# A change to a kernel

A Trainium2 kernel in Tile. Each change is traced through the code before it is run; then its result is given, and at the end why.

## The inputs

From the reference program:

~~~python
D_MODEL = 1024
BATCH = 1
SEQ = 1024
DEPTH = 2
PE_DIM = 256
EPS = 1e-6
NEG = -1e30
F32 = jnp.float32
CHUNK = 128
RET_HEADS = 4
RET_DK = 128
RET_DV = 256
ML_HEADS = 4
ML_DK = 128
ML_DV = 256
ML_CONV = 4
ML_F_BIAS_LO = 3.0
ML_F_BIAS_HI = 6.0
AB_SIZES = (RET_HEADS * RET_DK, RET_HEADS * RET_DK, RET_HEADS * RET_DV, RET_HEADS * RET_DV,
            ML_HEADS * ML_DK, ML_HEADS * ML_DK, ML_HEADS * ML_DV, ML_HEADS, ML_HEADS,
            ML_HEADS * ML_DV, ML_HEADS * ML_DV)
AB_IN = sum(AB_SIZES)
AB_MIX = RET_HEADS * RET_DV + ML_HEADS * ML_DV
NSA_HEADS = 16
NSA_GROUPS = 4
NSA_HPG = NSA_HEADS // NSA_GROUPS
NSA_DH = 64
CMP_STRIDE = 16
CMP_LEN = 2 * CMP_STRIDE
CMP_HIDDEN = 128
SEL_BLOCK = 64
SEL_TOPN = 4
WINDOW = 512
Q_BLOCK = 64
NSA_W = NSA_HEADS * NSA_DH
NSA_KV = NSA_GROUPS * NSA_DH
S5_GROUPS = 32
S5_GROUP_CH = 16
S5_STATE = 64
S5_WIDTH = S5_GROUPS * S5_GROUP_CH
CD_IN = sum(CD_SIZES)
CD_MIX = NSA_W + S5_WIDTH
~~~

The reference program's inputs, by name, type and shape:

~~~text
x: float32 [1, 1024, 1024]
p: float32 [2, 1, 1024, 256]
norm_pre: float32 [2, 1024]
norm_post: float32 [2, 1024]
pe_proj: float32 [2, 256, 1024]
pe_gate: float32 [2, 1024, 1024]
ab_w_in: float32 [1, 1024, 7176]
ret_norm: float32 [1, 1024]
ml_conv_w: float32 [1, 4, 1024]
ml_conv_b: float32 [1, 1024]
ml_gate_b: float32 [1, 8]
ml_norm: float32 [1, 1024]
ab_w_out: float32 [1, 2048, 1024]
cd_w_in: float32 [1, 1024, 4656]
cmp_pos_k: float32 [1, 32, 64]
cmp_pos_v: float32 [1, 32, 64]
cmp_w1_k: float32 [1, 2048, 128]
cmp_w2_k: float32 [1, 128, 64]
cmp_w1_v: float32 [1, 2048, 128]
cmp_w2_v: float32 [1, 128, 64]
s5_a_re: float32 [1, 32, 64]
s5_a_im: float32 [1, 32, 64]
s5_log_dt: float32 [1, 32]
s5_b_re: float32 [1, 32, 64, 16]
s5_b_im: float32 [1, 32, 64, 16]
s5_c_re: float32 [1, 32, 16, 64]
s5_c_im: float32 [1, 32, 16, 64]
s5_d: float32 [1, 512]
s5_w_glu: float32 [1, 512, 1024]
cd_w_out: float32 [1, 1536, 1024]
~~~

## The kernel

This version passes the check below. Parts that the changes do not touch are left out, as marked.

~~~python
from contextlib import ExitStack
import numpy as np
import concourse.bass as bass
import concourse.tile as tile
from concourse import mybir
import concourse._compat as _compat
def _quiet(msg, *args, **kwargs):
    pass
_compat.warn_once_per_call_stack = _quiet
_compat.log.warn_once_per_call_stack = _quiet
FT = mybir.dt.float32
FR = mybir.dt.float32r
AF = mybir.ActivationFunctionType
OP = mybir.AluOpType
AX = mybir.AxisListType
PSUM = bass.MemoryType.PSUM
DRAM = bass.MemoryType.DRAM
S = 1024
D = 1024
NT = 8
NEG = -1e30
EPS = 1e-6
def shape_constants():
# ... lines 24 to 27 left out
    sc = 128 ** -0.5
# ... lines 29 to 44 left out
    tt = 128 * np.arange(8)[None, :, None] + q[:, :, None]
# ... lines 46 to 71 left out
    lay, off = {}, 0
# ... lines 73 to 77 left out
def body(tc, A, out, dbg=None):
    nc = tc.nc
    v, s, g, t = nc.vector, nc.scalar, nc.gpsimd, nc.tensor
    ctx = ExitStack()
    def pool(name, bufs=1, **k):
        return ctx.enter_context(tc.tile_pool(name=name, bufs=bufs, **k))
    cst = pool("cst")
    dram = pool("dram", space=DRAM)
    wraw = pool("wraw", 3)
    wsp = pool("wsp", 6)
    sm = pool("sm", 4)
    px_ = ExitStack()
    psA = px_.enter_context(tc.tile_pool(name="psA", bufs=3, space=PSUM))
    psB = px_.enter_context(tc.tile_pool(name="psB", bufs=5, space=PSUM))
# ... lines 92 to 97 left out
    ident = C("ident")
# ... lines 99 to 102 left out
    def row_ap(ap, n, p=128):
        return bass.AP(tensor=ap.tensor, offset=ap.offset, ap=[[0, p], [1, n]])
    def mm(o, l, r, start, stop, **k):
        t.matmul(o, l, r, start=start, stop=stop, **k)
    def load_w(w, segs, kt0, nk=2, gain=None, wp=None):
        n = sum(b for _, b in segs)
        raw = wraw.tile([128, 2, 512], FT, name="raw", tag="raw")
# ... lines 110 to 114 left out
        wp = wp or wsp
        hi = wp.tile([128, 2, 512], FR, name="whi", tag="whi")
        lo = wp.tile([128, 2, 512], FR, name="wlo", tag="wlo")
# ... lines 118 to 126 left out
    def chunk(w, segs, nkt=8, kt0=0, gain=None):
        return [load_w(w, segs, kt0 + 2 * k, 2, gain) for k in range(nkt // 2)]
    def proj_tok(ps, uT, i, ck, n, c0=0, nkt=8, start=True, stop=True):
        uh, ul = uT
        for k in range(nkt):
            wh, wl = ck[k // 2]
            wh, wl = wh[:, k % 2, c0:c0 + n], wl[:, k % 2, c0:c0 + n]
            a, b = uh(k, i), ul(k, i)
            mm(ps, a, wh, start and k == 0, False)
            mm(ps, a, wl, False, False)
            mm(ps, b, wh, False, stop and k == nkt - 1)
    def proj_col(ps, uT, half, ck, c0, m=128, nkt=8):
# ... lines 139 to 146 left out
    def act_tiles(p, name):
        hi = [p.tile([128, 8, 512], FR, name=f"{name}h{i}") for i in range(2)]
        lo = [p.tile([128, 8, 512], FR, name=f"{name}l{i}") for i in range(2)]
# ... lines 150 to 156 left out
    def transpose_split(x, i, hi, lo, nk=8, off=None):
        for k4 in range(0, nk, 4):
            ps = psB.tile([128, 512], FT, name="trp", tag="psB")
            for k in range(4):
                t.transpose(ps[:, k * 128:(k + 1) * 128], x[:, (k4 + k) * 128:(k4 + k + 1) * 128], ident)
            ps3 = ps.rearrange("p (k n) -> p k n", k=4)
            if off is None:
                h_, l_ = hi[:, k4:k4 + 4, :], lo[:, k4:k4 + 4, :]
            else:
                h_, l_ = hi[:, k4:k4 + 4, off:off + 128], lo[:, k4:k4 + 4, off:off + 128]
            s.activation(h_, ps3, AF.Copy)
            v.tensor_tensor(l_, ps3, h_.bitcast(FT), op=OP.subtract)
    def rstd_of(ms, n, scale, name):
        a = sm.tile([128, n], FT, name=name + "a", tag=name + "a")
        v.tensor_scalar(a, ms, scale, EPS, op0=OP.mult, op1=OP.add)
        b = sm.tile([128, n], FT, name=name + "b", tag=name + "b")
        g.tensor_tensor(b, a, mhalf[:, :n], op=OP.pow)
        return b
    mixR = dram.tile([S, 1024], FT, name="mixR")
    mixM = dram.tile([S, 1024], FT, name="mixM")
    yD = dram.tile([S, D], FT, name="yD")
# ... lines 178 to 182 left out
    vD = dram.tile([S, 8, 2, 64], FT, name="vD")
    akD = dram.tile([64, S], FT, name="akD")
    zD = dram.tile([S, S], FT, name="zD")
    mixN = dram.tile([S, S], FT, name="mixN")
    mixS = dram.tile([128, 8, 512], FT, name="mixS")
    rho = cst.tile([128, 32], FT, name="rho")
    hD = [dram.tile([S, D], FT, name=f"hD{i}") for i in range(3)]
# ... lines 190 to 197 stand in the diff
    for i in range(NT):
        xt = p2.tile([128, D], FT, name="xt", tag="q")
        nc.scalar.dma_start(xt, xin[i * 128:(i + 1) * 128, :])
        u = p2.tile([128, D], FT, name="u", tag="k")
        ms = sm.tile([128, 1], FT, name="ms", tag="ms")
        s.activation(u, xt, AF.Square, accum_out=ms)
        r = rstd_of(ms, 1, 1.0 / D, "rs")
        v.scalar_tensor_tensor(u, xt, r, g0, op0=OP.mult, op1=OP.mult)
        transpose_split(u, i, uhi[i // 4], ulo[i // 4], off=(i % 4) * 128)
    dx = p2.tile([128, 4, 256], FT, name="dx", tag="oo").rearrange("p a b -> p (a b)")
    nc.scalar.dma_start(dx, A["consts"][:, NC0:NC0 + 1024])
    gL = [float((1.0 - 2.0 ** (-5.0 - h)) ** 128) for h in range(4)]
    def gate_z(z_ps, dst):
        th = sm.tile([128, 256], FT, name="th", tag="th")
        s.activation(th, z_ps, AF.Tanh, scale=0.5)
        v.scalar_tensor_tensor(dst, th, 1.0, z_ps, op0=OP.add, op1=OP.mult)
    def head_out(y, z, mv, rr, dst, col, c4):
        for c in range(4):
            v.tensor_scalar(y[:, c, :], y[:, c, :], mv[:, c, 0:1], rr[:, c:c + 1], op0=OP.subtract, op1=OP.mult)
        v.tensor_tensor(y, y, z, op=OP.mult)
        nc.sync.dma_start(dst[c4 * 128:(c4 + 4) * 128, col:col + 256].rearrange("(c p) e -> p c e", p=128), y)
    def retention_head(h):
        cA = chunk(W0, [(h * 128, 128), (512 + h * 128, 128)])
        qx = p2.tile([128, S], FT, name="qx", tag="q")
        kT = p2.tile([128, S], FT, name="kT", tag="k")
        xi = dx[:, 512 + h * 128:512 + (h + 1) * 128]
        for m in range(2):
            for half in range(2):
                ps = psA.tile([128, 512], FT, name="pj", tag="psA")
                proj_col(ps, uT, half, cA, m * 128)
                hs = slice(half * 512, (half + 1) * 512)
# ... lines 229 to 244 left out
        for c4 in range(0, NT, 4):
# ... lines 246 to 253 left out
            mv = sm.tile([128, 4, 2], FT, name="mv", tag="mv")
            for cc in range(4):
                c = c4 + cc
                cs = slice(c * 128, (c + 1) * 128)
                sp = psB.tile([128, 512], FT, name="scp", tag="psB")
                mm(sp[:, :128], kT[:, cs], qx[:, cs], True, True)
                sc = p2.tile([128, 128], FT, name="sc", tag="sc", bufs=3)
                v.tensor_tensor(sc, sp[:, :128], dx[:, h * 128:(h + 1) * 128], op=OP.mult)
                vc = vv[c // 4][:, cc, :256]
                yp = psB.tile([128, 512], FT, name="yp", tag="psB")
                mm(yp[:, :256], sc, vc, True, state is None)
                if state is not None:
                    mm(yp[:, :256], qx[:, cs], state[:, :256], False, True)
                s.activation(y[:, cc, :], yp[:, :256], AF.Copy)
                v.bn_stats(st[:, cc, :], y[:, cc, :])
                v.bn_aggr(mv[:, cc, :], st[:, cc, :])
                if c < NT - 1:
                    kp = psB.tile([128, 512], FT, name="kvp", tag="psB")
                    mm(kp[:, :256], kz[:, cc, :], vc, True, True)
                    ns = p2.tile([128, 257], FT, name="state", tag="state")
                    if state is None:
                        s.activation(ns[:, :256], kp[:, :256], AF.Copy)
                    else:
                        v.scalar_tensor_tensor(ns[:, :256], state[:, :256], gL[h], kp[:, :256],
                                               op0=OP.mult, op1=OP.add)
# ... lines 279 to 289 stand in the diff
    def mlstm_gates(ga):
        f = ga[:, :, 4:8]
        gn = p2.tile([128, 8, 36], FT, name="gn", tag="gn", bufs=1)
        g.memset(gn, 0.0)
        ab = sm.tile([128, 8, 4], FT, name="ab", tag="ab", bufs=1)
        v.scalar_tensor_tensor(ab, f, -1.0, f, op0=OP.mult, op1=OP.min)
        s.activation(ab, ab, AF.Exp)
        s.activation(ab, ab, AF.Ln, bias=1.0)
        v.scalar_tensor_tensor(gn[:, :, 32:36], f, 0.0, ab, op0=OP.min, op1=OP.subtract)
        v.tensor_copy(gn[:, :, 0:4], ga[:, :, 0:4])
        bc = p2.tile([128, S], FT, name="bc", tag="q")
        rt = p2.tile([128, S], FT, name="rt", tag="k")
        me = p2.tile([36, S], FT, name="me", tag="me", bufs=1)
        mr, er = me[0:4, :], me[32:36, :]
        one = p2.tile([36, 128], FT, name="one", tag="one", bufs=1)
        v.memset(one, 1.0)
        g.memset(rt, 0.0)
        for c4 in range(0, NT, 4):
            ps = psB.tile([128, 512], FT, name="gtp", tag="psB")
            for c in range(4):
                t.transpose(ps[:36, c * 128:(c + 1) * 128], gn[:, c4 + c, :], ident)
            for c in range(4):
                k = slice((c4 + c) * 128, (c4 + c + 1) * 128)
# ... lines 313 to 356 left out
        ps = psB.tile([128, 512], FT, name="spp", tag="psB")
# ... lines 358 to 362 left out
    def mlstm_head(h):
# ... lines 364 to 384 left out
        if h == 0:
            ga = sm.tile([128, 8, 8], FT, name="ga", tag="ga", bufs=1)
        for i in range(NT):
            if i % 4 == 0:
                z.append(p2.tile([128, 4, 256], FT, name="z", tag="z"))
            ps = psA.tile([128, 512], FT, name="pj", tag="psA")
            n = 264 if h == 0 else 256
            proj_tok(ps[:, :n], uT, i, cZ, n)
# ... lines 393 to 400 left out
        for i in range(NT):
            if i % 4 == 0:
                vv.append(p2.tile([128, 4, 257], FT, name="vv", tag="vv", bufs=3))
                g.memset(vv[-1][:, :, 256:257], 1.0)
                oo.append(p2.tile([128, 4, 256], FT, name="oo", tag="oo"))
            ps = psA.tile([128, 512], FT, name="pj", tag="psA")
# ... lines 407 to 412 stand in the diff
            sel = C("hsel")[:, h * 128:(h + 1) * 128]
            ps = psB.tile([128, 512], FT, name="mb", tag="psB")
            mm(ps, sel[0:4], me[0:4, hs], True, True)
            dm = p2.tile([128, 4, 128], FT, name="dm", tag="dm")
            v.scalar_tensor_tensor(dm, ps.rearrange("p (c n) -> p c n", c=4), -1.0,
                                   C("cmask")[:, None, :].to_broadcast([128, 4, 128]), op0=OP.mult, op1=OP.add)
            for c in range(4):
                s.activation(dm[:, c, :], dm[:, c, :], AF.Exp, bias=gc[:, c4 + c, h:h + 1])
            ps = psB.tile([128, 512], FT, name="eb", tag="psB")
            mm(ps, sel[32:36], me[32:36, hs], True, True)
            qx = p2.tile([128, 512], FT, name="qx", tag="qx", bufs=1)
            v.scalar_tensor_tensor(qx, qT[:, hs], 0.5, ps, op0=OP.mult, op1=OP.mult)
            kz = p2.tile([128, 4, 128], FT, name="kz", tag="kz")
            ps = psB.tile([128, 512], FT, name="ktp", tag="psB")
            for c in range(4):
                t.transpose(ps[:, c * 128:(c + 1) * 128], kT[:, (c4 + c) * 128:(c4 + c + 1) * 128], ident)
            for c in range(4):
                v.tensor_scalar(kz[:, c, :], ps[:, c * 128:(c + 1) * 128], wn[:, c4 + c, h:h + 1], None, op0=OP.mult)
            y = p2.tile([128, 1028], FT, name="y", tag="y")[:, :1024].rearrange("p (c e) -> p c e", c=4)
            st = sm.tile([128, 4, 6], FT, name="st", tag="st")
            mv = sm.tile([128, 4, 2], FT, name="mv", tag="mv")
            dn = sm.tile([128, 4], FT, name="dn", tag="dn")
            for cc in range(4):
                c = c4 + cc
                cs = slice(c * 128, (c + 1) * 128)
                sp = psB.tile([128, 512], FT, name="scp", tag="psB")
                mm(sp[:, :128], kT[:, cs], qT[:, cs], True, True)
                sc = p2.tile([128, 128], FT, name="sc", tag="sc", bufs=3)
                v.scalar_tensor_tensor(sc, sp[:, :128], 0.25 * DKS, dm[:, cc, :], op0=OP.mult, op1=OP.mult)
                vc = vv[c // 4][:, cc, :]
                yp = psB.tile([128, 512], FT, name="yp", tag="psB")
                mm(yp[:, :257], sc, vc, True, state is None)
                if state is not None:
                    mm(yp[:, :257], qx[:, cc * 128:(cc + 1) * 128], state, False, True)
                v.scalar_tensor_tensor(y[:, cc, :], oo[c // 4][:, cc, :], 1.0, yp[:, :256], op0=OP.add, op1=OP.mult)
                s.activation(dn[:, cc:cc + 1], yp[:, 256:257], AF.Copy)
                v.bn_stats(st[:, cc, :], y[:, cc, :])
                v.bn_aggr(mv[:, cc, :], st[:, cc, :])
                if c < NT - 1:
                    kp = psB.tile([128, 512], FT, name="kvp", tag="psB")
                    mm(kp[:, :257], kz[:, cc, :], vc, True, True)
                    ns = p2.tile([128, 257], FT, name="state", tag="state")
                    if state is None:
                        s.activation(ns, kp[:, :257], AF.Copy)
# ... lines 457 to 462 stand in the diff
            v.tensor_scalar(dn, dn, 0.5, None, op0=OP.mult)
            va = sm.tile([128, 4], FT, name="va", tag="va")
            v.tensor_tensor(va, dn, dn, op=OP.mult)
            v.tensor_tensor(va, va, mv[:, :, 1], op=OP.mult)
            rr = rstd_of(va, 4, 1.0, "hn")
            v.tensor_tensor(rr, rr, dn, op=OP.mult)
# ... lines 469 to 509 stand in the diff
        s.activation(jk, y, AF.Square, accum_out=ms)
        r = rstd_of(ms, 1, 1.0 / D, "rs")
        x = pw.tile([128, D], FT, name="xr", tag="xr", bufs=2)
        nc.scalar.dma_start(x, resid[i * 128:(i + 1) * 128, :])
        v.scalar_tensor_tensor(y, y, r, gpost, op0=OP.mult, op1=OP.mult)
        v.tensor_tensor(y, y, x, op=OP.add)
        nc.sync.dma_start(dst[i * 128:(i + 1) * 128, :], y)
    def gate_stage(pw, layer, ext, src, dst, nxt=None):
# ... lines 518 to 557 stand in the diff
        C1 = 6.28125
# ... lines 559 to 581 stand in the diff
        s.activation(ml, ml, AF.Exp)
        for dst, turn, add in ((pi, 0.0, 0.0), (pr, 0.25, float(np.pi / 2))):
            v.tensor_scalar(q, tn, float(1.0 / PI2), turn, op0=OP.mult, op1=OP.add)
            v.tensor_scalar(q, q, 12582912.0, -12582912.0, op0=OP.add, op1=OP.add)
            v.scalar_tensor_tensor(dst, q, -C1, tn, op0=OP.mult, op1=OP.add)
            v.scalar_tensor_tensor(dst, q, -C2, dst, op0=OP.mult, op1=OP.add)
            if add:
                v.tensor_scalar(dst, dst, add, None, op0=OP.add)
            v.tensor_scalar(dst, dst, 3.1415925, -3.1415925, op0=OP.min, op1=OP.max)
            s.activation(dst, dst, AF.Sin)
        c8, s8 = tl("c8", 32), tl("s8", 32)
        v.tensor_copy(c8, pr[:, :, 8])
        v.tensor_scalar(s8[0:64], pi[0:64, :, 8], 1.0, None, op0=OP.mult)
        v.tensor_scalar(s8[64:128], pi[64:128, :, 8], 1.0, None, op0=OP.mult)
        v.tensor_copy(rho, ml[:, :, 8])
        tt(pr, pr, ml, OP.mult)
        tt(pi, pi, ml, OP.mult)
        vr, vi = p.tile([128, 32, 8], FT, name="vr"), p.tile([128, 32, 8], FT, name="vi")
# ... lines 600 to 605 stand in the diff
        tt(l2, l2, tq, OP.add)
        v.reciprocal(l2, l2)
        v.tensor_scalar(a1, pr[:, :, 1], -1.0, None, op0=OP.add)
        tt(cr, a1, ar, OP.mult)
        tt(tq, pi[:, :, 1], ai, OP.mult)
        tt(cr, cr, tq, OP.add)
        tt(cr, cr, l2, OP.mult)
        tt(ci, pi[:, :, 1], ar, OP.mult)
        tt(tq, a1, ai, OP.mult)
        tt(ci, ci, tq, OP.subtract)
        tt(ci, ci, l2, OP.mult)
        B, JB = p.tile([128, 32, 16], FT, name="B5"), p.tile([128, 32, 16], FT, name="JB")
        bre, bim = (A[n][0].rearrange("g p c -> p g c") for n in ("s5_b_re", "s5_b_im"))
        nc.gpsimd.dma_start(B[0:64], bre)
        nc.gpsimd.dma_start(B[64:128], bim)
        nc.gpsimd.dma_start(JB[0:64], bim)
# ... lines 622 to 628 stand in the diff
        tt(bb, bb, tb, OP.add)
# ... lines 630 to 635 stand in the diff
            for k, dst in enumerate((cc, jc)):
                cn = p.tile([128, 128], FT, name="cn", tag="cn")
                rows = slice(m * 128, (m + 1) * 128)
                nc.gpsimd.dma_start(cn[:, 0:64], (cre, cim)[k][rows, :])
                nc.gpsimd.dma_start(cn[:, 64:128], (cim, cre)[k][rows, :])
                ps = psB.tile([128, 512], FT, name="ctp", tag="psB")
                t.transpose(ps[:, :128], cn, ident)
                d = dst[:, m * 8:(m + 1) * 8, :]
# ... lines 644 to 734 stand in the diff
    vl = p3.tile([128, 8, S], FR, name="vl")
    def acc1(x):
        def f(k, i=None, half=None, l=None):
            if l is not None:
                return x[:, k, l::8]
            if half is not None:
                return x[:, k, half * 512:(half + 1) * 512]
            return x[:, k, i * 128:(i + 1) * 128]
        return f
# ... lines 744 to 754 stand in the diff
        px_.close()
        ctx.close()
        return
    W1 = A["cd_w_in"][0]
    def proj_perm(ps, uT, l, ck, n):
        uh, ul = uT
        for k in range(8):
# ... lines 762 to 764 left out
            mm(ps, a, wh, k == 0, False)
            mm(ps, a, wl, False, False)
            mm(ps, b, wh, False, k == 7)
    with ExitStack() as e:
        ps5 = e.enter_context(tc.tile_pool(name="ps5", bufs=1, reuse_waits="tile"))
        pb = e.enter_context(tc.tile_pool(name="pb", bufs=2, reuse_waits="tile"))
        Sn = ps5.tile([128, 32, 8, 16], FT, name="Sn")
        ck = chunk(W1, [(3632, 512)])
        for l in range(8):
            ps = psA.tile([128, 512], FT, name="pj", tag="psA")
            proj_perm(ps, uT, l, ck, 512)
            s.activation(Sn[:, :, l, :], ps.rearrange("p (g c) -> p g c", g=32), AF.Copy)
        ck = chunk(W1, [(4144, 512)])
        for l in range(8):
            ps = psA.tile([128, 512], FT, name="pj", tag="psA")
# ... lines 780 to 833 left out
        for l in range(8):
            hi = pb.tile([128, 4, 128], FR, name="yhi", tag="yhi")
            lo = pb.tile([128, 4, 128], FR, name="ylo", tag="ylo")
# ... lines 837 to 843 left out
            th = pb.tile([128, 512], FT, name="th5", tag="th5")
# ... lines 845 to 857 left out
    def const_load(p, name, dst=None):
        o, n = LAY[name]
        x = dst if dst is not None else p.tile([128, n], FT, name="c_" + name)
        nc.scalar.dma_start(x, A["consts"][:, o:o + n])
        return x
    with ExitStack() as e:
        pc = e.enter_context(tc.tile_pool(name="pc", bufs=1, reuse_waits="tile"))
        pd = e.enter_context(tc.tile_pool(name="pd", bufs=2, reuse_waits="tile"))
# ... lines 866 to 870 left out
        for kv in range(2):
# ... lines 872 to 874 left out
            for m in range(2):
                for half in range(2):
# ... lines 877 to 879 left out
                    for b in range(2):
                        src = ps[b * 64:(b + 1) * 64, :]
# ... lines 882 to 925 left out
        for gg in range(4):
            for half in range(2):
                ps = psA.tile([128, 512], FT, name="pj", tag="psA")
                proj_col(ps, uT, half, ck, gg * 128)
                hi = pd.tile([128, 512], FR, name="ksh", tag="ksh")
                lo = pd.tile([128, 512], FR, name="ksl", tag="ksl")
# ... lines 932 to 957 left out
        for c in range(2):
            ck = chunk(W1, [(512 * c, 512)])
            for m in range(4):
                for half in range(2):
# ... lines 962 to 964 left out
                    for b in range(2):
                        src = ps[b * 64:(b + 1) * 64, :]
# ... lines 967 to 973 left out
    with ExitStack() as e:
        n1 = e.enter_context(tc.tile_pool(name="n1", bufs=1, reuse_waits="tile"))
        n2 = e.enter_context(tc.tile_pool(name="n2", bufs=2, reuse_waits="tile"))
        pS = e.enter_context(tc.tile_pool(name="pS", bufs=3, space=PSUM, reuse_waits="tile"))
        pT = e.enter_context(tc.tile_pool(name="pT", bufs=2, space=PSUM, reuse_waits="tile"))
        pV = e.enter_context(tc.tile_pool(name="pV", bufs=2, space=PSUM, reuse_waits="tile"))
        pC = e.enter_context(tc.tile_pool(name="pC", bufs=1, space=PSUM, reuse_waits="tile"))
# ... lines 981 to 990 left out
        def split(dst_shape, ps, tag, bufs):
            hi = n2.tile([128, 512], FR, name=tag + "h", tag=tag + "h", bufs=bufs)
            lo = n2.tile([128, 512], FR, name=tag + "l", tag=tag + "l", bufs=bufs)
# ... lines 994 to 996 left out
        def group(gg):
            K = []
            for b in range(2):
                kh = wsp.tile([128, 2, 512], FR, name="kh", tag="whi").rearrange("p a b -> p (a b)")
                kl = wsp.tile([128, 2, 512], FR, name="kl", tag="wlo").rearrange("p a b -> p (a b)")
                vt = wsp.tile([128, 2, 512], FR, name="vt", tag=("whi", "wlo")[b]).rearrange("p a (i d) -> p (a i) d", d=128)
                rows = slice(64 * b, 64 * b + 64)
# ... lines 1004 to 1010 left out
        def head(gg, i):
            rows = slice(i * 128, (i + 1) * 128)
# ... lines 1013 to 1024 left out
            sc = n2.tile([128, 4, 64], FT, name="scc", tag="scc")
# ... lines 1026 to 1057 left out
            ps = pC.tile([128, 512], FT, name="ct", tag="pc")
            for h in range(4):
                t.transpose(ps[:w, h * 128:(h + 1) * 128], sc[:, h, :w], ident)
            hi, lo = split(w, ps, "pth", 3)
            ps = pC.tile([128, 512], FT, name="co", tag="pc")
            for h in range(4):
                hs = slice(h * 128, (h + 1) * 128)
# ... lines 1065 to 1068 left out
        def scores(K, q2, q3, i, b, mask0, sums):
            nk = 128 * (i + 1) if b == 0 else 128 * min(i + 1, 5)
# ... lines 1071 to 1074 left out
            for h in range(4):
                pr = n2.tile([128, (S, 640)[b]], FT, name="pr", tag=f"pr{b}", bufs=(7, 7)[b])
                nm = n2.tile([128, 2], FT, name="nm", tag="nm", bufs=8)
                for c, (x, y) in enumerate(cuts):
                    ps = pS.tile([128, 512], FT, name="sc", tag="sc")
# ... lines 1080 to 1084 left out
                s.activation(pr[:, :nk], pr[:, :nk], AF.Exp, scale=-1.0, bias=nm[:, c:c + 1],
                             accum_out=sums[:, b, h:h + 1])
                P.append(pr)
            return P, k0, nk
        def values(K, P, k0, nk, o6, b):
            acc = pV.tile([128, 512], FT, name="av", tag="av")
            n = nk // 128
            for k in range(n):
                ps = pT.tile([128, 512], FT, name="pt", tag="pt")
                for h in range(4):
                    t.transpose(ps[:, h * 128:(h + 1) * 128], P[h][:, k * 128:(k + 1) * 128], ident)
                hi, lo = split(128, ps, "pth", 3)
# ... lines 1097 to 1108 left out
        for n, (gg, i) in enumerate(units):
            rows = slice(i * 128, (i + 1) * 128)
            cols = slice(256 * gg, 256 * gg + 256)
# ... lines 1112 to 1135 left out
            nc.sync.dma_start(mixN[rows, cols], zt)
    if dbg is not None and dbg["stop"] in ("nsa", "mix1"):
        nc.sync.dma_start(dbg["o"][:, :1024], mixN)
        if dbg["stop"] == "mix1":
            nc.sync.dma_start(dbg["o"][:, 1024:], mixS.rearrange("k l c -> (k l) c"))
        ctx.close()
        return
    qx_ = ExitStack()
    psA = qx_.enter_context(tc.tile_pool(name="psA2", bufs=3, space=PSUM, reuse_waits="tile"))
# ... lines 1145 to 1151 stand in the diff
        def sink_s(i, hf, ps):
            y = pq.tile([128, 512], FT, name="yr", tag="yr", bufs=3)
            s.activation(y, ps, AF.Copy)
            nc.sync.dma_start(yD[i * 128:(i + 1) * 128, hf * 512:(hf + 1) * 512], y)
        out_stage(pq, mixS.rearrange("k l c -> (k l) c"), W2, 8, ext, None, sink_s, nkt=4)
        ys1 = {}
        def sink_n(i, hf, ps):
            if hf == 0:
                ys1[i] = pq.tile([128, D], FT, name="y1", tag="y1", bufs=2)
                nc.scalar.dma_start(ys1[i], yD[i * 128:(i + 1) * 128, :])
            hs = slice(hf * 512, (hf + 1) * 512)
            v.tensor_tensor(ys1[i][:, hs], ys1[i][:, hs], ps, op=OP.add)
            if hf:
# ... lines 1165 to 1171 stand in the diff
    ctx.close()
_INS = {
    "x": (1, 1024, 1024), "p": (2, 1, 1024, 256), "norm_pre": (2, 1024), "norm_post": (2, 1024),
    "pe_proj": (2, 256, 1024), "pe_gate": (2, 1024, 1024), "ab_w_in": (1, 1024, 7176), "ret_norm": (1, 1024),
    "ml_conv_w": (1, 4, 1024), "ml_conv_b": (1, 1024), "ml_gate_b": (1, 8), "ml_norm": (1, 1024),
    "ab_w_out": (1, 2048, 1024), "cd_w_in": (1, 1024, 4656), "cmp_pos_k": (1, 32, 64), "cmp_pos_v": (1, 32, 64),
    "cmp_w1_k": (1, 2048, 128), "cmp_w2_k": (1, 128, 64), "cmp_w1_v": (1, 2048, 128), "cmp_w2_v": (1, 128, 64),
    "s5_a_re": (1, 32, 64), "s5_a_im": (1, 32, 64), "s5_log_dt": (1, 32), "s5_b_re": (1, 32, 64, 16),
# ... lines 1180 to 1182 left out
def kernel(**inputs):
# ... lines 1184 to 1187 left out
    arrays, A = {}, {}
    for name, shape in list(_INS.items()) + [("consts", CONST.shape)]:
# ... lines 1190 to 1192 left out
        A[name] = nc.dram_tensor(f"in_{name}_dram", a.shape, mybir.dt.from_np(a.dtype), kind="ExternalInput").ap()
    out = nc.dram_tensor("out_0_dram", (1, S, D), mybir.dt.float32, kind="ExternalOutput").ap()
    with _tile.TileContext(nc) as tc:
        body(tc, A, out[0])
    r = _run(nc, [arrays], core_ids=[0])
    return r.results[0]["out_0_dram"]
~~~

## The check

Each version is built for the chip and then run in the instruction-level simulator with its race detector on. The run must end, and the outputs must be finite and agree with the reference within bounds. A version can fail by a data race, a semaphore race, a deadlock, NaN or inf, wrong values, a read of memory that it has not written, or a refusal by the build. The simulator fills memory that was never written with NaN and refuses most reads of bytes that still belong to an earlier tile. Tile gives a tile its slot at its first write; tiles of one tag take their slots in the order in which the code first writes them, while other ready work may be reordered; a deadlock over slots is found when the kernel is built. The race detector takes semaphore waits and drains, with what follows from them, as order. Queue order serves between TensorE's matmuls and transposes, except in the row-tile case below; on another engine it does not order a compute instruction's write after an earlier compute instruction's read, whatever the distance. It also counts as data races, when nothing orders them, two engines on one PSUM bank and 32-partition quadrant, reads included; two matmuls from different row tiles of one tiling mode into one bank and quadrant; and two Pool instructions in which different Q7 cores both read or both write the same 16 partitions, the cores being counted from each operand's start partition. A wait on an engine's compute instruction covers its earlier compute instructions. Most reads of SBUF or PSUM bytes last written under another tensor's name are refused, padding included.

## Change 1, to the kernel above

~~~diff
--- before.py
+++ after.py
@@ -190,8 +190,9 @@
     W0 = A["ab_w_in"][0]
     xin = A["x"][0]
     ph1 = ExitStack()
-    p1 = ph1.enter_context(tc.tile_pool(name="p1", bufs=1, reuse_waits="tile"))
-    p2 = ph1.enter_context(tc.tile_pool(name="p2", bufs=2, reuse_waits="tile"))
+    ph2 = ExitStack()
+    p1 = ph1.enter_context(tc.tile_pool(name="p1", bufs=1, side="right", reuse_waits="tile"))
+    p2 = ph2.enter_context(tc.tile_pool(name="p2", bufs=2, reuse_waits="tile"))
     uT, uhi, ulo = act_tiles(p1, "u")
     g0 = p2.tile([128, 1028], FT, name="g0", tag="y")[:, :D]
     nc.sync.dma_start(g0, row_ap(A["norm_pre"][0], D))
@@ -279,11 +280,18 @@
                     state = ns
             rr = rstd_of(mv[:, :, 1], 4, 1.0, "hn")
             head_out(y, z[c4 // 4], mv, rr, mixR, h * 256, c4)
-    cw = cst.tile([128, 4, 8], FT, name="cw")
-    cb = cst.tile([128, 8], FT, name="cb")
-    for k in range(4):
-        nc.gpsimd.dma_start(cw[:, k, :], A["ml_conv_w"][0, k].rearrange("(j p) -> p j", p=128))
-    nc.gpsimd.dma_start(cb, A["ml_conv_b"][0].rearrange("(j p) -> p j", p=128))
+    cols = cst.tile([128, 56], FT, name="cols")
+    cw, cb, gn0 = cols[:, 0:32].rearrange("p (k j) -> p k j", k=4), cols[:, 32:40], cols[:, 40:56]
+    rows_ = p2.tile([64, 128], FT, name="rows", tag="sc", bufs=3)
+    for o, n, x in ((0, 32, A["ml_conv_w"][0].rearrange("k (j p) -> (k j) p", p=128)),
+                    (32, 8, A["ml_conv_b"][0].rearrange("(j p) -> j p", p=128)),
+                    (40, 8, A["ret_norm"][0].rearrange("(j p) -> j p", p=128)),
+                    (48, 8, A["ml_norm"][0].rearrange("(j p) -> j p", p=128))):
+        nc.scalar.dma_start(rows_[o:o + n, :], x)
+    ps = psB.tile([128, 512], FT, name="colp", tag="psB")
+    t.transpose(ps[:, :56], rows_[:56, :], ident[:56, :56])
+    v.tensor_copy(cols[:, 0:40], ps[:, 0:40])
+    v.tensor_scalar(gn0, ps[:, 40:56], 0.5, None, op0=OP.mult)
     gb = cst.tile([128, 8], FT, name="gb")
     nc.gpsimd.dma_start(gb, row_ap(A["ml_gate_b"][0], 8))
     DKS = 128 ** -0.5
@@ -407,6 +415,7 @@
             proj_tok(ps, uT, i, cB, 512)
             s.activation(vv[-1][:, i % 4, :256], ps[:, :256], AF.Copy)
             s.activation(oo[-1][:, i % 4, :], ps[:, 256:], AF.Tanh, scale=0.5)
+        yield
         state = None
         for c4 in range(0, NT, 4):
             hs = slice(c4 * 128, c4 * 128 + 512)
@@ -457,6 +466,7 @@
                     else:
                         v.scalar_tensor_tensor(ns, state, spb[:, h, c:c + 1], kp[:, :257], op0=OP.mult, op1=OP.add)
                     state = ns
+                yield
             v.scalar_tensor_tensor(dn, dn, -1.0, dn, op0=OP.mult, op1=OP.max)
             v.tensor_tensor(dn, dn, em[:, c4:c4 + 4, h], op=OP.max)
             v.reciprocal(dn, dn)
@@ -469,41 +479,54 @@
             head_out(y, z[c4 // 4], mv, rr, mixM, h * 256, c4)
     for h in range(4):
         retention_head(h)
-    for h in range(4):
-        mlstm_head(h)
-    if dbg is not None and dbg["stop"] == "mix":
-        nc.sync.dma_start(dbg["o"][:, :1024], mixR)
-        nc.sync.dma_start(dbg["o"][:, 1024:], mixM)
-        ph1.close()
-        px_.close()
-        ctx.close()
-        return
+    for h in range(3):
+        for _ in mlstm_head(h):
+            pass
+    last = mlstm_head(3)
+    next(last)
     ph1.close()
     class Ext:
-        def __init__(self, p, pattern):
-            self.p, self.pat, self.n = p, pattern, 0
+        def __init__(self, pools, pattern):
+            self.p, self.pat, self.n = dict(pools, w=wsp), pattern, 0
         def next(self):
             self.n += 1
-            return self.p if self.pat[(self.n - 1) % len(self.pat)] == "x" else wsp
+            return self.p[self.pat[(self.n - 1) % len(self.pat)]]
     def square_weights(w, ext, gain=None, kt0=0, nkt=8):
         return [[load_w(w, [(hf * 512, 512)], kt0 + 2 * k, 2, gain, ext.next()) for k in range(nkt // 2)]
                 for hf in range(2)]
     def local(hi, lo):
         return (lambda k, i=None: hi[:, k, :]), (lambda k, i=None: lo[:, k, :])
-    def out_stage(pw, src, w, kt0, ext, gain, sink, nkt=8, step=None):
+    def in_pairs(front, proj, after=None):
+        T = {0: front(0), 1: front(1)}
+        for i in range(0, NT, 2):
+            if i + 2 < NT:
+                T[i + 2] = front(i + 2)
+            proj(i, 0, T[i])
+            proj(i + 1, 0, T[i + 1])
+            proj(i, 1, T[i])
+            if i + 3 < NT:
+                T[i + 3] = front(i + 3)
+            if after is not None:
+                after(i)
+            proj(i + 1, 1, T[i + 1])
+            if after is not None:
+                after(i + 1)
+    def split_tile(pw, x, nk=8):
+        hi = pw.tile([128, 8, 128], FR, name="mhi", tag="thi", bufs=3)
+        lo = pw.tile([128, 8, 128], FR, name="mlo", tag="tlo", bufs=3)
+        transpose_split(x, 0, hi, lo, nk)
+        return hi, lo
+    def out_stage(pw, src, w, kt0, ext, gain, sink, nkt=8, after=None):
         wq = square_weights(w, ext, gain, kt0, nkt)
-        for i in range(NT):
+        def front(i):
             mt = pw.tile([128, 1024], FT, name="mt", tag="mt", bufs=2)
             nc.scalar.dma_start(mt[:, :nkt * 128], src[i * 128:(i + 1) * 128, :nkt * 128])
-            hi = pw.tile([128, 8, 128], FR, name="mhi", tag="thi", bufs=2)
-            lo = pw.tile([128, 8, 128], FR, name="mlo", tag="tlo", bufs=2)
-            transpose_split(mt, i, hi, lo, nkt)
-            for hf in range(2):
-                ps = psA.tile([128, 512], FT, name="op", tag="psA")
-                proj_tok(ps, local(hi, lo), i, wq[hf], 512, nkt=nkt)
-                sink(i, hf, ps)
-            if step is not None:
-                next(step, None)
+            return split_tile(pw, mt, nkt)
+        def proj(i, hf, T):
+            ps = psA.tile([128, 512], FT, name="op", tag="psA")
+            proj_tok(ps, local(*T), i, wq[hf], 512, nkt=nkt)
+            sink(i, hf, ps)
+        in_pairs(front, proj, after)
     def post_norm(pw, i, y, gpost, resid, dst):
         jk = pw.tile([128, D], FT, name="jk", tag="jk", bufs=1)
         ms = sm.tile([128, 1], FT, name="ms", tag="ms")
@@ -518,40 +541,47 @@
         wq = square_weights(A["pe_gate"][layer], ext)
         wp = pw.tile([128, 2, D], FT, name="wp", tag="wp", bufs=1)
         nc.sync.dma_start(wp, A["pe_proj"][layer].rearrange("(k p) c -> p k c", p=128))
-        for i in range(NT):
+        def front(i):
             rows = slice(i * 128, (i + 1) * 128)
-            h1 = pw.tile([128, D], FT, name="h1", tag="mt", bufs=2)
+            h1 = pw.tile([128, D], FT, name="h1", tag="h1", bufs=3)
             nc.scalar.dma_start(h1, src[rows, :])
             pt = pw.tile([128, 256], FT, name="pt", tag="pt", bufs=1)
             nc.scalar.dma_start(pt, A["p"][layer, 0, rows, :])
-            hi = pw.tile([128, 8, 128], FR, name="hhi", tag="thi", bufs=2)
-            lo = pw.tile([128, 8, 128], FR, name="hlo", tag="tlo", bufs=2)
-            transpose_split(h1, i, hi, lo)
+            T = split_tile(pw, h1)
             ps = psB.tile([128, 512], FT, name="ptp", tag="psB")
             for k in range(2):
                 t.transpose(ps[:, k * 128:(k + 1) * 128], pt[:, k * 128:(k + 1) * 128], ident)
             pT = pw.tile([128, 2, 128], FT, name="pT", tag="pT", bufs=1)
             s.activation(pT, ps[:, :256].rearrange("p (k n) -> p k n", k=2), AF.Copy)
-            for hf in range(2):
-                hs = slice(hf * 512, (hf + 1) * 512)
-                pp = psB.tile([128, 512], FT, name="pp", tag="psB")
-                for k in range(2):
-                    mm(pp, pT[:, k, :], wp[:, k, hs], k == 0, k == 1)
-                ps = psA.tile([128, 512], FT, name="gp", tag="psA")
-                proj_tok(ps, local(hi, lo), i, wq[hf], 512)
-                th = pw.tile([128, 512], FT, name="th2", tag="th2", bufs=2)
-                s.activation(th, ps, AF.Tanh, scale=0.5)
-                v.scalar_tensor_tensor(th, th, 1.0, pp, op0=OP.add, op1=OP.mult)
-                v.scalar_tensor_tensor(h1[:, hs], th, 0.5, h1[:, hs], op0=OP.mult, op1=OP.add)
-            nc.sync.dma_start(dst[rows, :], h1)
-            if nxt is not None:
-                uhi, ulo, gpre = nxt
-                u = pw.tile([128, D], FT, name="u1", tag="u1", bufs=1)
-                ms = sm.tile([128, 1], FT, name="ms", tag="ms")
-                s.activation(u, h1, AF.Square, accum_out=ms)
-                r = rstd_of(ms, 1, 1.0 / D, "rs")
-                v.scalar_tensor_tensor(u, h1, r, gpre, op0=OP.mult, op1=OP.mult)
-                transpose_split(u, i, uhi[i // 4], ulo[i // 4], off=(i % 4) * 128)
+            return h1, T, pT
+        def proj(i, hf, X):
+            h1, T, pT = X
+            hs = slice(hf * 512, (hf + 1) * 512)
+            pp = psB.tile([128, 512], FT, name="pp", tag="psB")
+            for k in range(2):
+                mm(pp, pT[:, k, :], wp[:, k, hs], k == 0, k == 1)
+            ps = psA.tile([128, 512], FT, name="gp", tag="psA")
+            proj_tok(ps, local(*T), i, wq[hf], 512)
+            th = pw.tile([128, 512], FT, name="th2", tag="th2", bufs=2)
+            s.activation(th, ps, AF.Tanh, scale=0.5)
+            v.scalar_tensor_tensor(th, th, 1.0, pp, op0=OP.add, op1=OP.mult)
+            v.scalar_tensor_tensor(h1[:, hs], th, 0.5, h1[:, hs], op0=OP.mult, op1=OP.add)
+            if hf:
+                nc.sync.dma_start(dst[i * 128:(i + 1) * 128, :], h1)
+                if nxt is not None:
+                    u = pw.tile([128, D], FT, name="u1", tag="u1", bufs=1)
+                    ms = sm.tile([128, 1], FT, name="ms", tag="ms")
+                    s.activation(u, h1, AF.Square, accum_out=ms)
+                    r = rstd_of(ms, 1, 1.0 / D, "rs")
+                    v.scalar_tensor_tensor(u, h1, r, nxt[2], op0=OP.mult, op1=OP.mult)
+                    us[i] = u
+        us = {}
+        def turn(i):
+            u = us.pop(i)
+            transpose_split(u, i, nxt[0][i // 4], nxt[1][i // 4], off=(i % 4) * 128)
+        in_pairs(front, proj, None if nxt is None else lambda i: turn(i - 1) if i else None)
+        if nxt is not None:
+            turn(NT - 1)
     def s5_prepare(e):
         p = e.enter_context(tc.tile_pool(name="s5p", bufs=1, reuse_waits="tile"))
         PI2 = 2.0 * np.pi
@@ -559,23 +589,32 @@
         C2 = float(PI2 - C1)
         def tt(o, a, b, op):
             v.tensor_tensor(o, a, b, op=op)
+        def gt(o, a, b, op):
+            g.tensor_tensor(o, a, b, op=op)
         def tl(name, n, tag=None):
             return p.tile([128, n], FT, name=name, tag=tag or name)
         ar, ai, ld = tl("ar", 32), tl("ai", 32), tl("ld", 32)
-        for hf in range(2):
-            for src, dst in ((A["s5_a_re"][0], ar), (A["s5_a_im"][0], ai)):
-                nc.gpsimd.dma_start(dst[hf * 64:hf * 64 + 64, :], src.rearrange("g p -> p g"))
+        an = p.tile([32, 2, 2, 64], FT, name="an")
+        for k, src in enumerate((A["s5_a_re"][0], A["s5_a_im"][0])):
+            for hf in range(2):
+                nc.gpsimd.dma_start(an[:, k, hf, :], src)
         nc.gpsimd.dma_start(ld, row_ap(A["s5_log_dt"][0], 32))
+        yield
+        ps = psB.tile([128, 512], FT, name="anp", tag="psB")
+        for k in range(2):
+            t.transpose(ps[:, k * 32:(k + 1) * 32], an[:, k].rearrange("g a p -> g (a p)"), ident[:32, :32])
+        v.tensor_copy(ar, ps[:, 0:32])
+        v.tensor_copy(ai, ps[:, 32:64])
         s.activation(ld, ld, AF.Exp)
         x, th = tl("x5", 32), tl("th5", 32)
         tt(x, ar, ld, OP.mult)
         tt(th, ai, ld, OP.mult)
         shp = [128, 32, 9]
-        ml = p.tile(shp, FT, name="ml")
-        tn = p.tile(shp, FT, name="tn")
+        ml = p.tile(shp, FT, name="ml", tag="wt")
+        tn = p.tile(shp, FT, name="tn", tag="tmp5")
         pr = p.tile(shp, FT, name="pr")
         pi = p.tile(shp, FT, name="pi")
-        q = p.tile(shp, FT, name="q5")
+        q = p.tile(shp, FT, name="q5", tag="vt")
         for l in range(9):
             v.tensor_scalar(ml[:, :, l], x, float(l), None, op0=OP.mult)
             v.tensor_scalar(tn[:, :, l], th, float(l), None, op0=OP.mult)
@@ -600,6 +639,7 @@
         for l in range(8):
             v.tensor_copy(vr[:, :, l], pr[:, :, 7 - l])
             v.tensor_copy(vi[:, :, l], pi[:, :, 7 - l])
+        yield
         l2, a1, cr, ci, tq = tl("l2", 32), tl("a1", 32), tl("cr", 32), tl("ci", 32), tl("tq", 32)
         tt(l2, ar, ar, OP.mult)
         tt(tq, ai, ai, OP.mult)
@@ -622,7 +662,7 @@
         nc.gpsimd.dma_start(JB[64:128], bre)
         v.tensor_scalar(JB[0:64], JB[0:64], -1.0, None, op0=OP.mult)
         bb, jb = p.tile([128, 32, 16], FT, name="bb"), p.tile([128, 32, 16], FT, name="jb")
-        tb = p.tile([128, 32, 16], FT, name="tb")
+        tb = p.tile([128, 32, 16], FT, name="tb", tag="MC")
         crb, cib = (z[:, :, None].to_broadcast([128, 32, 16]) for z in (cr, ci))
         tt(bb, B, crb, OP.mult)
         tt(tb, JB, cib, OP.mult)
@@ -630,6 +670,7 @@
         tt(jb, JB, crb, OP.mult)
         tt(tb, B, cib, OP.mult)
         tt(jb, jb, tb, OP.subtract)
+        yield
         cc, jc = B, JB
         cre, cim = (A[n][0].rearrange("g c p -> (g c) p") for n in ("s5_c_re", "s5_c_im"))
         for m in range(4):
@@ -644,91 +685,108 @@
                 sv = ps[:, :128].rearrange("p (g c) -> p g c", g=8)
                 v.tensor_scalar(d[0:64], sv[0:64], -1.0 if k else 1.0, None, op0=OP.mult)
                 v.tensor_scalar(d[64:128], sv[64:128], -1.0, None, op0=OP.mult)
-        hs = p.tile([16, 4, 256], FT, name="hs")
+        hs = p.tile([16, 2, 256], FT, name="hs")
         v.memset(hs, 0.0)
         yield
-        for b in range(8):
-            gs = slice(b * 4, b * 4 + 4)
-            tmp = p.tile([128, 4, 9, 16], FT, name="tmp5", tag="tmp5")
+        for b in range(16):
+            gs = slice(b * 2, b * 2 + 2)
+            tmp = p.tile([128, 2, 9, 16], FT, name="tmp5", tag="tmp5")
             def power(o, n, l0, x1, p1, x2, p2, op):
-                sh = [128, 4, n, 16]
+                sh = [128, 2, n, 16]
                 a = lambda z: z[:, gs, None, :].to_broadcast(sh)
                 w = lambda z: z[:, gs, l0:l0 + n][:, :, :, None].to_broadcast(sh)
                 tt(o, a(x1), w(p1), OP.mult)
                 tt(tmp[:, :, :n, :], a(x2), w(p2), OP.mult)
                 tt(o, o, tmp[:, :, :n, :], op)
-            vt = p.tile([128, 4, 8, 16], FT, name="vt", tag="vt")
+            vt = p.tile([128, 2, 8, 16], FT, name="vt", tag="vt")
             power(vt, 8, 0, bb, vr, jb, vi, OP.add)
-            wt = p.tile([128, 4, 9, 16], FT, name="wt", tag="wt")
+            wt = p.tile([128, 2, 9, 16], FT, name="wt", tag="wt")
             power(wt, 9, 0, cc, pr, jc, pi, OP.add)
-            MO = p.tile([128, 4, 2, 128], FT, name="MO", tag="MO")
+            MO = p.tile([128, 2, 2, 128], FT, name="MO", tag="MO")
             v.tensor_copy(MO[:, :, 0, :].rearrange("p q (l c) -> p q l c", l=8), wt[:, :, 1:9, :])
-            o2 = p.tile([128, 4, 8, 16], FT, name="o2", tag="o2")
+            o2 = p.tile([128, 2, 8, 16], FT, name="o2", tag="o2")
             power(o2, 8, 1, jc, pr, cc, pi, OP.subtract)
             v.tensor_copy(MO[0:64, :, 1, :], o2[0:64].rearrange("p q l c -> p q (l c)"))
             v.tensor_scalar(MO[64:128, :, 1, :], o2[64:128].rearrange("p q l c -> p q (l c)"), -1.0, None, op0=OP.mult)
             nc.gpsimd.dma_start(s5D[:, gs, 192:448], MO.rearrange("p q a n -> p q (a n)"))
             yield
-            MC = p.tile([128, 4, 2, 128], FT, name="MC", tag="MC")
+            MC = p.tile([128, 2, 2, 128], FT, name="MC", tag="MC")
             ct, sn = MC[:, :, 0, :], MC[:, :, 1, :]
-            v.tensor_copy(ct[:, :, 0], c8[:, gs])
-            v.tensor_copy(sn[:, :, 0], s8[:, gs])
-            ta = p.tile([128, 4, 64], FT, name="ta", tag="ta")
+            g.tensor_copy(ct[:, :, 0], c8[:, gs])
+            g.tensor_copy(sn[:, :, 0], s8[:, gs])
+            ta = p.tile([128, 2, 64], FT, name="ta", tag="ta")
             n = 1
             while n < 128:
-                sh = [128, 4, n]
+                sh = [128, 2, n]
                 cn_, sn_ = ct[:, :, n - 1:n].to_broadcast(sh), sn[:, :, n - 1:n].to_broadcast(sh)
                 c_, s_, u_ = ct[:, :, 0:n], sn[:, :, 0:n], ta[:, :, 0:n]
-                tt(ct[:, :, n:2 * n], c_, cn_, OP.mult)
-                tt(u_, s_, sn_, OP.mult)
-                tt(ct[:, :, n:2 * n], ct[:, :, n:2 * n], u_, OP.subtract)
-                tt(sn[:, :, n:2 * n], s_, cn_, OP.mult)
-                tt(u_, c_, sn_, OP.mult)
-                tt(sn[:, :, n:2 * n], sn[:, :, n:2 * n], u_, OP.add)
+                gt(ct[:, :, n:2 * n], c_, cn_, OP.mult)
+                gt(u_, s_, sn_, OP.mult)
+                gt(ct[:, :, n:2 * n], ct[:, :, n:2 * n], u_, OP.subtract)
+                gt(sn[:, :, n:2 * n], s_, cn_, OP.mult)
+                gt(u_, c_, sn_, OP.mult)
+                gt(sn[:, :, n:2 * n], sn[:, :, n:2 * n], u_, OP.add)
                 n *= 2
-            v.tensor_scalar(sn[64:128], sn[64:128], -1.0, None, op0=OP.mult)
+            g.tensor_scalar(sn[64:128], sn[64:128], -1.0, None, op0=OP.mult)
             nc.gpsimd.dma_start(s5D[:, gs, 448:704], MC.rearrange("p q a n -> p q (a n)"))
-            MA = p.tile([128, 4, 192], FT, name="MA", tag="MA")
+            MA = p.tile([128, 2, 192], FT, name="MA", tag="MA")
             ps = psB.tile([128, 512], FT, name="vtp", tag="psB")
-            for k in range(4):
+            for k in range(2):
                 t.transpose(ps[:, k * 128:(k + 1) * 128], vt[:, k, :, :], ident)
-            p4 = ps.rearrange("p (q n) -> p q n", q=4)
+            p4 = ps[:, :256].rearrange("p (q n) -> p q n", q=2)
             s.activation(MA[:, :, 0:128], p4, AF.Copy)
             s.activation(MA[:, :, 128:192], p4[:, :, 0:64], AF.Copy)
             nc.gpsimd.dma_start(s5D[:, gs, 0:192], MA)
             ps = psB.tile([128, 512], FT, name="hp", tag="psB")
-            for k in range(4):
-                mm(ps[:16, k * 128:(k + 1) * 128], bb[:, b * 4 + k, :], wt[:, k, 0:8, :].rearrange("p l c -> p (l c)"), True, True)
-            s.activation(hs[:, :, 128:256], ps[:16, :].rearrange("p (q n) -> p q n", q=4), AF.Copy)
+            for k in range(2):
+                mm(ps[:16, k * 128:(k + 1) * 128], bb[:, b * 2 + k, :], wt[:, k, 0:8, :].rearrange("p l c -> p (l c)"), True, True)
+            s.activation(hs[:, :, 128:256], ps[:16, :256].rearrange("p (q n) -> p q n", q=2), AF.Copy)
             nc.gpsimd.dma_start(h5D[:, gs, :], hs)
             yield
     Wo = A["ab_w_out"][0]
-    with ExitStack() as e:
-        ext = Ext(e.enter_context(tc.tile_pool(name="wext", bufs=5, reuse_waits="tile")), "xw")
-        pq = e.enter_context(tc.tile_pool(name="pq", bufs=1, reuse_waits="tile"))
-        gn0 = pq.tile([128, 16], FT, name="gn0")
-        nc.gpsimd.dma_start(gn0[:, :8], A["ret_norm"][0].rearrange("(k p) -> p k", p=128))
-        nc.gpsimd.dma_start(gn0[:, 8:], A["ml_norm"][0].rearrange("(k p) -> p k", p=128))
-        v.tensor_scalar(gn0, gn0, 0.5, None, op0=OP.mult)
-        gpost = pq.tile([128, D], FT, name="gpost")
-        nc.sync.dma_start(gpost, row_ap(A["norm_post"][0], D))
-        def sink_r(i, hf, ps):
-            y = pq.tile([128, 512], FT, name="yr", tag="yr", bufs=3)
-            s.activation(y, ps, AF.Copy)
-            nc.sync.dma_start(yD[i * 128:(i + 1) * 128, hf * 512:(hf + 1) * 512], y)
-        prep = s5_prepare(e)
-        next(prep)
-        out_stage(pq, mixR, Wo, 0, ext, lambda k: gn0[:, k:k + 1], sink_r, step=prep)
-        ys = {}
-        def sink_m(i, hf, ps):
-            if hf == 0:
-                ys[i] = pq.tile([128, D], FT, name="y1", tag="y1", bufs=2)
-                nc.scalar.dma_start(ys[i], yD[i * 128:(i + 1) * 128, :])
-            hs = slice(hf * 512, (hf + 1) * 512)
-            v.tensor_tensor(ys[i][:, hs], ys[i][:, hs], ps, op=OP.add)
-            if hf:
-                post_norm(pq, i, ys[i], gpost, xin, hD[0])
-        out_stage(pq, mixM, Wo, 8, ext, lambda k: gn0[:, k:k + 1], sink_m, step=prep)
+    gain = lambda k: gn0[:, k:k + 1]
+    e1 = ExitStack()
+    pr_ = e1.enter_context(tc.tile_pool(name="pr", bufs=1, side="right", reuse_waits="tile"))
+    xr_ = e1.enter_context(tc.tile_pool(name="wextr", bufs=4, side="right", reuse_waits="tile"))
+    def sink_r(i, hf, ps):
+        y = pr_.tile([128, 512], FT, name="yr", tag="yr", bufs=1)
+        s.activation(y, ps, AF.Copy)
+        nc.sync.dma_start(yD[i * 128:(i + 1) * 128, hf * 512:(hf + 1) * 512], y)
+    def after_r(i):
+        for _ in range(2):
+            next(last, None)
+        if i == 3:
+            for _ in last:
+                pass
+            ph2.close()
+            state_["xl"] = ph4.enter_context(tc.tile_pool(name="wextl", bufs=2, reuse_waits="tile"))
+            state_["pq"] = e2.enter_context(tc.tile_pool(name="pq", bufs=1, reuse_waits="tile"))
+            state_["prep"] = s5_prepare(e2)
+        if i >= 3:
+            next(state_["prep"])
+            next(state_["prep"])
+    ph4, e2, state_ = ExitStack(), ExitStack(), {}
+    out_stage(pr_, mixR, Wo, 0, Ext(dict(r=xr_), "rrrrwwww"), gain, sink_r, after=after_r)
+    xl_, pq, prep = state_["xl"], state_["pq"], state_["prep"]
+    gpost = pq.tile([128, D], FT, name="gpost")
+    nc.sync.dma_start(gpost, row_ap(A["norm_post"][0], D))
+    ys = {}
+    def sink_m(i, hf, ps):
+        if hf == 0:
+            ys[i] = pq.tile([128, D], FT, name="y1", tag="y1", bufs=3)
+            nc.scalar.dma_start(ys[i], yD[i * 128:(i + 1) * 128, :])
+        hs = slice(hf * 512, (hf + 1) * 512)
+        v.tensor_tensor(ys[i][:, hs], ys[i][:, hs], ps, op=OP.add)
+        if hf:
+            post_norm(pq, i, ys[i], gpost, xin, hD[0])
+    def after_m(i):
+        for _ in range(4):
+            next(prep, None)
+    out_stage(pr_, mixM, Wo, 8, Ext(dict(r=xr_, l=xl_), "wwllrrrr"), gain, sink_m, after=after_m)
+    for _ in prep:
+        pass
+    e2.close()
+    e1.close()
     ph3 = ExitStack()
     p3 = ph3.enter_context(tc.tile_pool(name="p3", bufs=1, side="right", reuse_waits="tile"))
     vh = p3.tile([128, 8, S], FR, name="vh")
@@ -744,11 +802,12 @@
     uT = (acc1(vh), acc1(vl))
     halves = [[x[:, :, hf * 512:(hf + 1) * 512] for hf in range(2)] for x in (vh, vl)]
     with ExitStack() as e:
-        ext = Ext(e.enter_context(tc.tile_pool(name="wext2", bufs=3, reuse_waits="tile")), "xwxwxwww")
+        ext = Ext(dict(l=xl_), "wwwwwwll")
         pw = e.enter_context(tc.tile_pool(name="pw", bufs=1, reuse_waits="tile"))
         gpre = pw.tile([128, D], FT, name="gpre", tag="gpre")
         nc.sync.dma_start(gpre, row_ap(A["norm_pre"][1], D))
         gate_stage(pw, 0, ext, hD[0], hD[1], (halves[0], halves[1], gpre))
+    ph4.close()
     if dbg is not None and dbg["stop"] == "l0":
         nc.sync.dma_start(dbg["o"], hD[1])
         ph3.close()
@@ -1145,7 +1204,7 @@
     psB = qx_.enter_context(tc.tile_pool(name="psB2", bufs=5, space=PSUM, reuse_waits="tile"))
     W2 = A["cd_w_out"][0]
     with ExitStack() as e:
-        ext = Ext(e.enter_context(tc.tile_pool(name="wext3", bufs=6, reuse_waits="tile")), "xw")
+        ext = Ext(dict(x=e.enter_context(tc.tile_pool(name="wext3", bufs=6, reuse_waits="tile"))), "xw")
         pq = e.enter_context(tc.tile_pool(name="pq3", bufs=1, reuse_waits="tile"))
         gpost1 = pq.tile([128, D], FT, name="gpost")
         nc.sync.dma_start(gpost1, row_ap(A["norm_post"][1], D))
@@ -1165,7 +1224,7 @@
                 post_norm(pq, i, ys1[i], gpost1, hD[1], hD[2])
         out_stage(pq, mixN, W2, 0, ext, None, sink_n)
     with ExitStack() as e:
-        ext = Ext(e.enter_context(tc.tile_pool(name="wext4", bufs=6, reuse_waits="tile")), "xw")
+        ext = Ext(dict(x=e.enter_context(tc.tile_pool(name="wext4", bufs=6, reuse_waits="tile"))), "xw")
         pw = e.enter_context(tc.tile_pool(name="pw4", bufs=1, reuse_waits="tile"))
         gate_stage(pw, 1, ext, hD[2], out if out is not None else dbg["o"])
     qx_.close()
~~~

### Trace

1. The hunks in order.
- `p1` moves to the right side; `p2` gets its own stack `ph2`.
- `cw`, `cb`, `gn0` become views of `cols`, filled from `rows_` (tag "sc") by a transpose into psB.
- Two `yield`s make `mlstm_head` a generator; head 3 is paused after its projections, then `ph1.close()`.
- `Ext` takes a dict of pools. `in_pairs` and `split_tile` are new (tags thi and tlo, `bufs=3`). `out_stage` uses them.
- `gate_stage` uses `in_pairs`; `h1` gets tag "h1", `bufs=3`; `pt`, `pT`, `u1` keep `bufs=1`; the transposes of `u` move to `turn`.
- `s5_prepare`: `an` load and transposes; `ml`, `tn`, `q`, `tb` share tags wt, tmp5, vt, MC; 16 blocks of 2 groups; the MC doubling moves to Pool.
- Layer-0 output stages: pools pr, wextr, wextl, pq; `after_r` drives `last` and `prep`; y1 `bufs=3`, yr `bufs=1`.
- Gate stage 0 pattern "wwwwwwll"; `ph4.close()`; wext3 and wext4 are wrapped in dicts.

2. The `cols` block. The four DMAs write rows 0:32, 32:40, 40:48 and 48:56 of `rows_`; `t.transpose(ps[:, :56], rows_[:56, :], ident[:56, :56])` reads only those. Row `k*8+j` becomes column `k*8+j`, which matches `"p (k j) -> p k j", k=4`. Both evacuations run on VectorE, and `gn0` columns 0:8 and 8:16 hold ret_norm and ml_norm times 0.5 as before. All 56 columns are written before use.

3. The paused head. Does head 3 read `uT` after `ph1.close()`? The printed lines after the first `yield` read `me`, `qT`, `kT`, `vv`, `oo`, `z`, `gc`, `wn`, `em`, `spb` and the constants, besides tiles they write themselves, none of them `p1`. Lines 364 to 384 precede the yield. Resumption yields 8 times: `after_r(0..2)` takes 6, `after_r(3)` takes 2 more and `for _ in last` finishes the second `head_out` before `ph2.close()`. `mixR` is complete before the first stage, and `mixM` before the second.

4. `in_pairs` order, i=0: front(0), front(1), front(2), proj(0,0), proj(1,0), proj(0,1), front(3), after(0), proj(1,1), after(1). In `out_stage`, thi and tlo hold tiles 0, 1, 2 in three slots; front(3) comes after proj(0,1), the last reader of tile 0. At i=2 front(4) follows proj(1,1). `mt` (`bufs=2`) is read only inside `front`. For y1: ys[0] and ys[1] are live together, then ys[2] and ys[3], within 3 slots. The out stages fit.

5. Weight slots. "rrrrwwww" takes 4 from `xr_` and 4 of 6 from `wsp`. "wwllrrrr" takes the 2 free `wsp` slots, 2 of `xl_`, and 4 `xr_` slots freed by the last half-0 projection of the earlier stage. "wwwwwwll" needs 6 `wsp` slots, freed when both out stages end, and the 2 `xl_` slots. No reader of those earlier weights depends on a later stage, so no cycle forms here.

6. `prep` count and shared tags. Yields: 4 before the block loop, 2 per block, 36 in all. `after_r(3..7)` takes 10 by bare `next`, below 36; `after_m` takes the other 26 with a default. Tag wt: `ml` is last read by `tt(pi, pi, ml, OP.mult)`, before block 0 writes `wt`. Tags tmp5 and vt: `tn` and `q` are last read in the sine loop. Tag MC: `tb` is last read by `tt(jb, jb, tb, OP.subtract)`. Each single slot is free in time. `an` is written in all four `[k, hf]` parts; its transpose gives partitions `(a p)`, the doubled layout of the old loads.

7. Pool doubling. All operands are SBUF, so Pool may touch them. In each `gt` call all operands span 128 partitions from 0. `g.tensor_scalar(sn[64:128], sn[64:128], ...)` starts at partition 64; by the check's counting, cores 0 to 3 serve it, while earlier Pool writes of `sn` used cores 4 to 7 there. The Trainium skill, "GPSIMD Engine Reference", states that consecutive Pool instructions are no barrier between cores and need a semaphore wait. This instruction reads and rewrites `sn`, so it depends on the last `gt` into `sn`; whether every earlier access is ordered turns on waits the builder emits. A race is possible, not shown.

8. `gate_stage`, tag pT. The tile is `pT = pw.tile([128, 2, 128], FT, name="pT", tag="pT", bufs=1)`, written in `front` by `s.activation(pT, ps[:, :256]...)`. Its readers moved to `proj`: `mm(pp, pT[:, k, :], wp[:, k, hs], ...)` for both halves. With one slot, pT(1) waits for proj(0,1)'s matmuls and pT(2) for proj(1,1)'s. That alone is no cycle, since ready work may be reordered. Can proj(0,1) run while the later fronts are stalled?

9. Tag psB, five slots, in code order. front(0): trp, trp, ptp(0). front(1): trp, trp, ptp(1). front(2): trp, trp, ptp(2). Then pp(0,0), pp(1,0), pp(0,1). The trp tiles and ptp(0) free normally. ptp(1) is held until pT(1) is written, ptp(2) until pT(2) is written. `pt` (`bufs=1`) is read by the ptp transposes, so it frees. Two slots are held and three remain, so space alone does not block. pp(0,0) is written, and `th` releases it.

10. Order within the tag. pp(1,0) is first written by `mm(pp, pT[:, 0, :], ...)` with pT(1). pp(0,1) has the same tag "psB" and is written later in the code, and tiles of one tag are first written in code order. So pp(0,1) waits for pp(1,0); pp(1,0) needs pT(1); pT(1) needs the only pT slot, which pT(0) holds until the matmuls into pp(0,1) have read it. The cycle is closed on the first pair, and extra psB slots do not open it.

11. The rest of `gate_stage`. `h1` with 3 slots fits: front(3) follows proj(0,1) and its store. Tag u1, one slot: proj(0,1) writes u(0), after(0) does nothing, proj(1,1) writes u(1), and only after(1) runs `turn(0)`, which reads u(0). u(1) waits for turn(0); turn(0)'s trp tiles follow pp(1,1) in psB order, and pp(1,1) is written without u(1). At i=2, u(2) waits for turn(1), whose trp follows pp(2,1), again independent. This reorders without a cycle. Layer 1's gate stage has the same pT cycle.

12. Space. The SBUF total cannot be formed, since `p2`'s tiles are partly in lines left out; pr (about 34 KiB) and wextr (32 KiB) replace `p1`'s 64 KiB while `p2` lives, so a space refusal cannot be excluded. Pools close last-opened first on each side.

13. Weighing. The pT cycle of step 10 follows from printed lines and holds on every schedule; a slot deadlock is found at build, before the possible Pool race of step 7 could be met. A space refusal could come earlier but is not shown. The forecast is a deadlock in the first `gate_stage`.

Verdict before the run: it deadlocks (chance of passing: 5 in 100).

### Result

The version deadlocked.

~~~text
DeadlockException: Deadlock detected!
Tile whi_9810 (needed by I-9812, InstActivation from kernel.py::119) is waiting for a slot of tag 'whi' (without tag= or offset=, a tile's tag is its name) of pool 'wsp' (bufs=6); all of that tag's slots are held by whi_8855, whi_8861, whi_8867, whi_8873, whi_8879, whi_8885.
Tile raw_9826 (needed by I-9827, InstDMACopy from kernel.py::112) is waiting for a slot of tag 'raw' (without tag= or offset=, a tile's tag is its name) of pool 'wraw' (bufs=3); all of that tag's slots are held by raw_9808, raw_9814, raw_9820.
Tile h1_9083 (needed by I-9084, InstDMACopy from kernel.py::547) is waiting for a slot of tag 'h1' (without tag= or offset=, a tile's tag is its name) of pool 'pw' (bufs=3); all of that tag's slots are held by h1_8903, h1_8928, h1_8953.
Tile pT_8951 (needed by I-8952, InstActivation from kernel.py::555) is waiting for a slot of tag 'pT' (without tag= or offset=, a tile's tag is its name) of pool 'pw' (bufs=1); all of that tag's slots are held by pT_8926.
Tile pt_9165 (needed by I-9166, InstDMACopy from kernel.py::549) is waiting for a slot of tag 'pt' (without tag= or offset=, a tile's tag is its name) of pool 'pw' (bufs=1); all of that tag's slots are held by pt_9085.
Tile th2_9136 (needed by I-9137, InstActivation from kernel.py::566) is waiting for a slot of tag 'th2' (without tag= or offset=, a tile's tag is its name) of pool 'pw' (bufs=2); all of that tag's slots are held by th2_9038, th2_9070.
If the tiles on a line above must be live at the same time, raise bufs= for their tag or give some of them another tag.
  line 1254, in kernel: with _tile.TileContext(nc) as tc:
~~~

## Why change 1 failed

Another version passed the same check. Against the failing version (the hunks that bear on the fault; 2 others are left out):

~~~diff
--- before.py
+++ after.py
@@ -545,18 +545,19 @@
             rows = slice(i * 128, (i + 1) * 128)
             h1 = pw.tile([128, D], FT, name="h1", tag="h1", bufs=3)
             nc.scalar.dma_start(h1, src[rows, :])
-            pt = pw.tile([128, 256], FT, name="pt", tag="pt", bufs=1)
-            nc.scalar.dma_start(pt, A["p"][layer, 0, rows, :])
-            T = split_tile(pw, h1)
-            ps = psB.tile([128, 512], FT, name="ptp", tag="psB")
-            for k in range(2):
-                t.transpose(ps[:, k * 128:(k + 1) * 128], pt[:, k * 128:(k + 1) * 128], ident)
-            pT = pw.tile([128, 2, 128], FT, name="pT", tag="pT", bufs=1)
-            s.activation(pT, ps[:, :256].rearrange("p (k n) -> p k n", k=2), AF.Copy)
-            return h1, T, pT
+            return h1, split_tile(pw, h1)
         def proj(i, hf, X):
-            h1, T, pT = X
+            h1, T = X
             hs = slice(hf * 512, (hf + 1) * 512)
+            if hf == 0:
+                pt = pw.tile([128, 512], FT, name="pt", tag="th2", bufs=2)[:, :256]
+                nc.scalar.dma_start(pt, A["p"][layer, 0, i * 128:(i + 1) * 128, :])
+                ps = psB.tile([128, 512], FT, name="ptp", tag="psB")
+                for k in range(2):
+                    t.transpose(ps[:, k * 128:(k + 1) * 128], pt[:, k * 128:(k + 1) * 128], ident)
+                pTs[i] = pw.tile([128, 2, 128], FT, name="pT", tag="pT", bufs=2)
+                s.activation(pTs[i], ps[:, :256].rearrange("p (k n) -> p k n", k=2), AF.Copy)
+            pT = pTs[i]
             pp = psB.tile([128, 512], FT, name="pp", tag="psB")
             for k in range(2):
                 mm(pp, pT[:, k, :], wp[:, k, hs], k == 0, k == 1)
~~~

The message's line `pT_8951 ... waiting for a slot of tag 'pT' ... (bufs=1) ... held by pT_8926` is pT(1) waiting on pT(0): 8926 lies between `h1_8903` and `h1_8928`, 8951 between `h1_8928` and `h1_8953`. `in_pairs` runs proj(0,0), proj(1,0), proj(0,1), so pT(0) and pT(1) must be live together, but `front` allocates `pT` with `bufs=1`.

The rule comes from the check: tiles of one tag are first written in code order. pp(1,0) needs pT(1). pp(0,1) shares tag "psB" and is written after it. pT(0) is freed only when pp(0,1)'s matmuls have read it. The cycle closes on the first pair. The h1, pt and th2 lines likely follow from it: the two `th2` tiles likely wait for `pp` tiles never written. The whi and raw lines likely wait on this stage's six `wsp` weights.

The passing kernel also had `pT` at `bufs=1`; its loop ran both halves of tile i before the next `pT`.

The repair moves the `pT` block into `proj` under `if hf == 0:` with `tag="pT", bufs=2`. pT(0) and pT(1) take the two slots, and pT(2) is written in proj(2,0), after proj(0,1) and proj(1,1). This cures the pT cycle.

On a chip. The build stops while the instructions are being ordered, so no program exists and nothing reaches a chip.

The trace in hindsight. Step 10 decided it, and the message's pT line matches. Step 11 is false at i=2. The count in step 6 holds: 4 yields plus 2 × 16 is 36, 10 taken by `after_r`, 26 left. Step 3 rested partly on left-out lines, and step 12's total could not be formed; no space refusal came before the deadlock. Step 7's possible Pool race was not reached in this run; the printed repair hunk does not touch those lines, and the two hunks left out are not shown. Step 11's claim that u1 reorders without a cycle misses front(5). u(2) waits for turn(1), and turn(1)'s trp tiles follow front(5)'s in psB order. Those read h1(5), which needs a slot of tag "h1". h1(2) holds its slot until u(2) is written, and h1(3) and h1(4) have readers later still. This second cycle lies behind the first, so the message has no u1 line. The printed hunk does not remove it, so its cure must lie in the hunks left out.

To carry over. When a loop is reordered so that the steps of tiles i and i+1 interleave, count for each tag how many tiles lie between first write and last read in the new code order and compare with `bufs`; a later reader cannot jump ahead if its output shares a tag with the stalled step's output.
